# Two-layer hybrid: latent attention with gating, then an S5 state-space layer

A Trainium2 kernel in Tile, and a series of changes to it. Each change is traced through the code, then its result is given.

The kernel first projects the inputs, gate by gate, into tiles that stay in SBUF, while fp32 values are carried as a rounded `hi` part plus a `lo` remainder and multiplied by `mm3`. The attention loop then runs over 80 units, five per head: `score` fills a two-bank `sc` tile, `softmax` writes `p`, `turn` transposes it into `pth` and `ptl`, and `values` and `up_values` finish the head into `G`. The lists from `prep` build the next head's operands during the current head, and `s5_chunk` prepares state-space tables in the same loop. Later parts form the residual, run the S5 recurrence and apply the gated output. Semaphores are generated from tracked accesses, so order comes from data dependencies and from the slots of each tag.

## The inputs

The reference program's inputs, by name, type and shape:

~~~text
x: float32 [1, 512, 1024]
c: float32 [1, 1024]
ctx: float32 [1, 256, 1024]
c_ctx: float32 [1024]
w_mod: float32 [2, 1024, 3072]
b_mod: float32 [2, 3072]
ln_g: float32 [2, 1024]
ln_b: float32 [2, 1024]
mla_w_in: float32 [1, 1024, 2496]
mla_q_norm: float32 [1, 256]
mla_kv_norm: float32 [1, 128]
mla_w_uq: float32 [1, 256, 3072]
mla_w_uk: float32 [1, 128, 16, 128]
mla_w_uv: float32 [1, 128, 16, 128]
mla_w_out: float32 [1, 2048, 1024]
s5_w_in: float32 [1, 1024, 4096]
s5_lam_re: float32 [1, 2, 128, 64]
s5_lam_im: float32 [1, 2, 128, 64]
s5_log_dt: float32 [1, 2, 128]
s5_b_re: float32 [1, 2, 128, 64, 16]
s5_b_im: float32 [1, 2, 128, 64, 16]
s5_c_re: float32 [1, 2, 128, 16, 64]
s5_c_im: float32 [1, 2, 128, 16, 64]
s5_d: float32 [1, 2048]
s5_w_glu: float32 [1, 2048, 4096]
s5_b_glu: float32 [1, 4096]
s5_w_out: float32 [1, 2048, 1024]
cv_w_in: float32 [0, 1024, 6144]
cv_dw: float32 [0, 31, 2048]
cv_dw_b: float32 [0, 2048]
cv_ln_g: float32 [0, 2048]
cv_ln_b: float32 [0, 2048]
cv_w_out: float32 [0, 2048, 1024]
~~~

## The kernel

This version passes the check below. Parts that the changes do not touch are left out, as marked.

~~~python
import itertools
from contextlib import ExitStack
import concourse.bass as bass
import concourse.tile as tile
from concourse import mybir
from concourse._compat import with_exitstack
from concourse.masks import make_identity
F32 = mybir.dt.float32
F32R = mybir.dt.float32r
I32 = mybir.dt.int32
AF = mybir.ActivationFunctionType
ALU = mybir.AluOpType
AX = mybir.AxisListType
PSUM = bass.MemoryType.PSUM
DRAM = bass.MemoryType.DRAM
P = 128
D = 1024
KC = D // P
TL, TC = 512, 256
T = TL + TC
NT = T // P
HEADS = 16
SCALE = 192.0 ** -0.5
ALPHA = 4.0 ** 0.25
EPS = 1e-6
@with_exitstack
def hybrid_mla_s5(ctx, tc, I, O):
    nc = tc.nc
    def mkpool(**k):
        return tc.tile_pool(**k) if k.get("space") == DRAM else tc.tile_pool(reuse_waits="tile", **k)
    pe, dve, act, pool, sp = nc.tensor, nc.vector, nc.scalar, nc.gpsimd, nc.sync
    def f(ap):
        return ap.bitcast(F32)
    const = ctx.enter_context(mkpool(name="const", bufs=1))
    dram = ctx.enter_context(mkpool(name="dram", bufs=1, space=DRAM))
    gvs = ctx.enter_context(ExitStack())
    gv = gvs.enter_context(mkpool(name="gv", bufs=HEADS, side="right"))
    ident = const.tile([P, P], F32, name="ident")
    make_identity(nc, ident)
    ones = const.tile([P, P], F32, name="ones")
    dve.memset(ones, 1.0)
    cT = const.tile([P, KC, 2], F32, name="cT")
    sp.dma_start(out=cT, in_=I["cT"])
    sT = const.tile([P, KC, 2], F32, name="sT")
    act.activation(sT, cT, AF.Tanh, scale=0.5)
    dve.scalar_tensor_tensor(sT, sT, 1.0, cT, op0=ALU.add, op1=ALU.mult)
    dve.tensor_scalar_mul(sT, sT, 0.5)
    bmod = const.tile([P, 2, 24], F32, name="bmod")
    pool.dma_start(out=bmod, in_=I["bmod"])
    nrm = const.tile([P, 3], F32, name="nrm")
    pool.dma_start(out=nrm, in_=I["nrm"])
    def split(hi, lo, src):
        return act.copy(hi, src).ins, dve.tensor_sub(lo, src, f(hi)).ins
    def wsplit(wp, src, n=1024):
        raw = wp.tile([P, n], F32, name="wraw", bufs=2)
        sp.dma_start(out=raw, in_=src)
        hi = wp.tile([P, n], F32R, name="whi")
        lo = wp.tile([P, n], F32R, name="wlo")
        split(hi, lo, raw)
        return hi, lo
    def half_split(src, hi, lo):
        act.activation(hi, src, AF.Copy, scale=0.5)
        dve.scalar_tensor_tensor(lo, src, 0.5, f(hi), op0=ALU.mult, op1=ALU.subtract)
        return hi, lo
    def mm3(ps, lh, ll, rh, rl, first, last):
        pe.matmul(ps, lh, rh, start=first, stop=False)
        pe.matmul(ps, lh, rl, start=False, stop=False)
        pe.matmul(ps, ll, rh, start=False, stop=last)
    LC = ((0, TL), (TL, T))
    FIRST = (0, 2, 3)
    modc, gtrow = {}, {}
    def mod_steps(blocks, wt, ps, work, n):
        mps = ps.tile([P, 512], F32, name="modps", bufs=2)
        rows = work.tile([P, 512], F32, name=f"modrow{n}", bufs=1)
        loaded = {}
        def load(kc):
            loaded[kc] = [wt()[:, :512] for _ in blocks]
            for w, (layer, c0) in zip(loaded[kc], blocks):
                sp.dma_start(out=w, in_=I["w_mod"][layer, kc * P:(kc + 1) * P, c0:c0 + 512])
        def step(kc):
            for j, w in enumerate(loaded.pop(kc)):
                pe.matmul(mps[32 * j:32 * j + 2, :], sT[:, kc, :], w, start=(kc == 0), stop=(kc == KC - 1))
            if kc == KC - 1:
                dve.memset(rows, 0.0)
                for j in range(4):
                    act.copy(rows[32 * j:32 * j + 2, :], mps[32 * j:32 * j + 2, :])
        return rows, [(lambda kc=kc: load(kc), lambda kc=kc: step(kc)) for kc in range(KC)]
    def ss_blocks(layer):
        return [(layer, 512 * j) for j in range(4)]
    GT_BLOCKS = [(layer, 2048 + 512 * j) for layer in range(2) for j in range(2)]
    def mod_ss(layer, rows, ps):
        cps = ps.tile([P, 512], F32, name="mm")[:, :32].rearrange("p (b j s) -> p b j s", j=4, s=2)
        sel = ident.rearrange("p (j x) -> p j x", x=32)[:, :, 0:2]
        for b in range(4):
            pe.matmul(cps[:, b, :, :], rows[:, P * b:P * (b + 1)], sel, start=True, stop=True)
        cps = cps.rearrange("p b j s -> p j b s")
        m = const.tile([P, 16, 2], F32, name=f"modc{layer}")
        dve.tensor_tensor(m.rearrange("p (j b) s -> p j b s", b=4), cps,
                          bmod[:, layer, 0:16].rearrange("p (j b) -> p j b", b=4).unsqueeze(3).broadcast_to([P, 4, 4, 2]),
                          op=ALU.add)
        dve.tensor_scalar_add(m[:, 8:16, :], m[:, 8:16, :], 1.0)
        modc[layer] = m
    def mod_gt(rows, work):
        for layer in range(2):
            gtrow[layer] = dram.tile([2, D], F32, name=f"gtd{layer}")
        for j, (layer, c0) in enumerate(GT_BLOCKS):
            q = slice(32 * j, 32 * j + 2)
            c = slice(c0 - 2048, c0 - 1536)
            br = work.tile([P, 512], F32, name="wmod", bufs=2)
            sp.dma_start(out=br[q, :], in_=I["bgt"][layer, c].unsqueeze(0).broadcast_to([2, 512]))
            dve.tensor_add(br[q, :], br[q, :], rows[q, :])
            sp.dma_start(out=gtrow[layer][:, c], in_=br[q, :])
    def newton_rsqrt(y, t, ms):
        act.activation(y, ms, AF.Abs_reciprocal_sqrt)
        dve.tensor_mul(t, y, y)
        dve.tensor_mul(t, t, ms)
        dve.tensor_scalar(t, t, -0.5, 1.5, op0=ALU.mult, op1=ALU.add)
        dve.tensor_mul(y, y, t)
    ws, order = {}, {}
    lo_, up_ = slice(0, 64), slice(64, 128)
    G = []
    GR, NCH = 128, 32
    lamd = dram.tile([P, 5, 3, GR], F32, name="lamd")
    pind = dram.tile([8, GR, 2, P], F32, name="pind")
    pwd = dram.tile([P, 2, 8, GR], F32, name="pwd")
    ccid = dram.tile([P, 3, GR], F32, name="ccid")
    wod = [dram.tile([P, 4, 2, P], F32, name=f"wod{i}") for i in range(NCH)]
    kd = dram.tile([GR, 16, 240], F32, name="kd")
    def s5_params(take, mm):
        def slots(k):
            return take()[:, :k * GR].rearrange("p (s g) -> p s g", g=GR)
        arena = [slots(6) for _ in range(3)]
        n = [0]
        def new():
            n[0] += 1
            return arena[n[0] // 6 % 3][:, n[0] % 6, :]
        def tt(a, b, op):
            o = new()
            dve.tensor_tensor(o, a, b, op=op)
            return o
        def ts(a, s1, op0, s2=None, op1=None):
            o = new()
            if s2 is None:
                dve.tensor_scalar(o, a, s1, None, op0=op0)
            else:
                dve.tensor_scalar(o, a, s1, s2, op0=op0, op1=op1)
            return o
        def stt(a, s, b, op0, op1):
            o = new()
            dve.scalar_tensor_tensor(o, a, s, b, op0=op0, op1=op1)
            return o
        A, S, M = ALU.add, ALU.subtract, ALU.mult
        T1, T2, keep, pk = slots(6), slots(6), slots(6), slots(6)
        def hold(i, a):
            dve.tensor_copy(T1[:, i, :], a)
            return T1[:, i, :]
        MAGIC = 12582912.0
        def rnd(a):
            return ts(a, MAGIC, A, MAGIC, S)
# ... lines 160 to 267 left out
    def s5_chunk(work, mm, c, pw, cci, half, dcol, eyek):
        gs = slice(4 * c, 4 * c + 4)
        cb = work.tile([P, 4, 2, 32], F32, name="cb", bufs=2)
        sp.dma_start(out=cb, in_=I["CB"][:, gs])
        wo = work.tile([P, 4, 2, P], F32, name="wo", bufs=2)
        t1 = work.tile([P, 4, 8, 16], F32, name="wt1", bufs=1)
        t2 = work.tile([P, 4, 8, 16], F32, name="wt2", bufs=1)
        cr, ci = (cb[:, :, r, 0:16].unsqueeze(2).broadcast_to([P, 4, 8, 16]) for r in range(2))
        pr, pi = (pw[:, r, :, gs].rearrange("p j g -> p g j").unsqueeze(3).broadcast_to([P, 4, 8, 16]) for r in range(2))
        wr, wi = (wo[:, :, r, :].rearrange("p g (j c) -> p g j c", c=16) for r in range(2))
        pool.tensor_tensor(t1, cr, pr, op=ALU.mult)
        pool.tensor_tensor(t2, ci, pi, op=ALU.mult)
        pool.tensor_tensor(wr, t1, t2, op=ALU.subtract)
        pool.tensor_tensor(t1, cr, pi, op=ALU.mult)
        pool.tensor_tensor(t2, ci, pr, op=ALU.mult)
        pool.tensor_tensor(wi, t1, t2, op=ALU.add)
        sp.dma_start(out=wod[c], in_=wo)
        b1 = work.tile([P, 4, 2, 16], F32, name="b1", bufs=1)
        b2 = work.tile([P, 4, 2, 16], F32, name="b2", bufs=1)
        bb = cb[:, :, :, 16:32]
        dve.tensor_tensor(b1, bb, cci[:, 0:2, gs].rearrange("p r g -> p g r").unsqueeze(3).broadcast_to([P, 4, 2, 16]),
                          op=ALU.mult)
        dve.tensor_tensor(b2, bb[:, :, ::-1, :], cci[:, 2, gs].unsqueeze(2).unsqueeze(3).broadcast_to([P, 4, 2, 16]),
                          op=ALU.mult)
        dve.tensor_tensor(b1, b1, b2, op=ALU.add)
        bk = work.tile([P, 4, 2, 48], F32, name="bk", bufs=1)
        dve.memset(bk[:, :, :, 32:48], 0.0)
        for d in range(2):
            act.activation(bk[:, :, :, 16 * d:16 * d + 16], b1, AF.Copy, scale=half[:, d:d + 1])
        o = mm(P)
        for r in range(2):
            for q in range(4):
                pe.matmul(o[32 * q:32 * q + 32, :], bk[:, q, r, 0:32], wo[:, q, r, :], start=(r == 0), stop=False)
        for r in range(2):
            for q in range(4):
                pe.matmul(o[32 * q:32 * q + 32, 0:16], bk[:, q, r, 16:48], wo[:, q, r, 112:128],
                          start=False, stop=(r == 1))
        ks = work.tile([P, P], F32, name="ks", bufs=2)
        act.copy(ks, o)
        dve.scalar_tensor_tensor(ks[:, 0:16], eyek, dcol[:, c:c + 1], ks[:, 0:16], op0=ALU.mult, op1=ALU.add)
        for q in range(4):
            sp.dma_start(out=kd[4 * c + q, :, 112:240], in_=ks[32 * q:32 * q + 16, :])
            sp.dma_start(out=kd[4 * c + q, :, 0:112], in_=ks[32 * q + 16:32 * q + 32, 0:112])
# ... lines 311 to 313 left out
    def win_load(c, pt, bt):
        gs = slice(4 * c, 4 * c + 4)
        sp.dma_start(out=pt, in_=pind[:, gs].rearrange("i g r x -> i (g r x)").unsqueeze(1).broadcast_to([8, 16, 1024]))
        sp.dma_start(out=bt, in_=I["Bc"][:, gs].rearrange("c g r x -> c (g r x)").unsqueeze(0).broadcast_to([8, 16, 1024]))
# ... lines 318 to 326 left out
    def win_early(tables, scratch, engs, more):
        while stores:
            c, pt = stores.pop()
            wid[c] = dram.tile([P, 4, 2, P], F32, name=f"wid{c}")
# ... lines 331 to 339 left out
    with ExitStack() as ctx_:
        qkv = ctx_.enter_context(mkpool(name="qkv", bufs=1))
        cs = qkv.tile([P, 2, TL], F32, name="cs")
        K1 = qkv.tile([P, T], F32R, name="K1")
        K2 = qkv.tile([P, T], F32R, name="K2")
        Ch = qkv.tile([P, T], F32R, name="Ch")
        Cl = qkv.tile([P, T], F32R, name="Cl")
        Vh = qkv.tile([P, NT, P], F32R, name="Vh")
        Vl = qkv.tile([P, NT, P], F32R, name="Vl")
        Qh = [qkv.tile([P, T], F32R, name=f"Qh{i}") for i in range(2)]
        Ql = [qkv.tile([P, T], F32R, name=f"Ql{i}") for i in range(2)]
        ls = ctx_.enter_context(mkpool(name="l_s", bufs=1))
        def t768(dtype=F32):
            return ls.tile([P, T], dtype, name="t768", bufs=4)
        def t512():
            return ls.tile([P, 512], F32, name="wmod", bufs=2)
        lmm, lw = [None], [None]
        ropes, hd = {}, {}
        def qp(i):
            return ls.tile([P, 512], F32, name=f"modrow{i}")
        def turn_rows(dst, src):
            for i in range(8):
                sp.dma_start(out=dst[16 * i:16 * i + 16, :], in_=src[16 * (i ^ 1):16 * (i ^ 1) + 16, :])
        def stack(src, dst0, dst1, sl):
            act.copy(dst0[lo_, sl], src[lo_])
            act.copy(dst1[up_, sl], src[up_])
            dve.tensor_sub(dst0[up_, sl], src[lo_], f(dst0)[lo_, sl])
            dve.tensor_sub(dst1[lo_, sl], src[up_], f(dst1)[up_, sl])
        def rope_steps(hp):
            st = {}
            def load():
                raw = qp(0)[:, :256]
                sp.dma_start(out=raw, in_=I["uqr"][hp])
                st["w"] = lw[0]("whi"), lw[0]("wlo")
                split(*st["w"], raw)
                ropes[hp] = [(t768(F32R), ls.tile([P, TL], F32R, name=f"xp{e}", bufs=2))
                             for e in range(2)]
            def up(a, b):
                wh, wl = st["w"]
                o = lmm[0](b - a)
                for kc in range(2):
                    k = slice(kc * P, (kc + 1) * P)
                    mm3(o, wh[:, k], wl[:, k], Qh[kc][:, a:b], Ql[kc][:, a:b], kc == 0, kc == 1)
                return o
            def plain():
                load()
                (f0, _), (f1, _) = ropes[hp]
                st["q"], st["t"] = qp(1), qp(0)
                o = up(0, TL)
                act.copy(st["q"], o)
                turn_rows(st["t"], st["q"])
                stack(st["q"], f0, f1, slice(0, TL))
            def plain_ctx():
                (f0, _), (f1, _) = ropes[hp]
                stack(up(TL, T), f0, f1, slice(TL, T))
            def turned():
                (_, p0), (_, p1) = ropes[hp]
                q, t = st["q"], st["t"]
                dve.tensor_mul(q, q, cs[:, 0, :])
                dve.tensor_mul(t, t, cs[:, 1, :])
                dve.tensor_add(q, q, t)
                stack(q, p0, p1, slice(0, TL))
            return [plain, plain_ctx, turned]
        def abs_steps(h):
            st = hd.setdefault(h, {})
            def fold():
                wa = t512()
                sp.dma_start(out=wa, in_=I["absw"][h])
                st["u"] = ls.tile([P, P], F32R, name="uh", bufs=1), ls.tile([P, P], F32R, name="ul", bufs=1)
                split(*st["u"], wa[:, 384:512])
                st["a"] = ls.tile([P, 2, P], F32R, name="ah", bufs=1), ls.tile([P, 2, P], F32R, name="al", bufs=1)
                o = lmm[0](256).rearrange("p (a b) -> p a b", b=P)
                for i in range(2):
                    pe.matmul(o[:, i, :], wa[:, i * P:(i + 1) * P], wa[:, 256:384], start=True, stop=True)
                split(*st["a"], o)
                st["q"] = [ls.tile([P, T], F32R, name=n) for n in (("qd0", "qd1"), ("ckv", "kr"))[h % 2]]
            def absorb(a, b):
                ah, al = st["a"]
                qh, ql = st["q"]
                o = lmm[0](b - a)
                for kc in range(2):
                    mm3(o, ah[:, kc, :], al[:, kc, :], Qh[kc][:, a:b], Ql[kc][:, a:b], kc == 0, kc == 1)
                split(qh[:, a:b], ql[:, a:b], o)
            return [fold, lambda: absorb(0, TL), lambda: absorb(TL, T)]
        def prep(h):
            s = abs_steps(h)
            if h % 2 == 0:
                r = rope_steps(h // 2)
                return [[s[0], r[0]], [s[1]], [r[1], s[2]], [r[2]], []]
            return [[s[0]], [s[1]], [s[2]], [], []]
        with mkpool(name="in_h", bufs=KC) as hp, mkpool(name="in_w", bufs=3) as wp, \
                mkpool(name="in_p", bufs=6, space=PSUM) as ps:
            work = ls
            def mm(n=512):
                return ps.tile([P, 512], F32, name="mm")[:, :n]
            lmm[0], lw[0] = mm, lambda n: wp.tile([P, 1024], F32R, name=n)[:, :256]
            hh, hl, first = [], [], {}
            modc[0] = const.tile([P, 16, 2], F32, name="modc0")
            sel = work.tile([P, 2, 2], F32, name="sel")
            row1 = work.tile([P, 512], F32, name="modrow1", bufs=1)
            sTw = row1[:, 0:256].rearrange("p (k x) -> p k x", x=32)
            dve.memset(sTw, 0.0)
            dve.tensor_copy(sTw[:, :, 0:2], sT)
            i4 = ident.rearrange("p (j x) -> p j x", x=32)
            dve.tensor_add(sel, i4[:, 0:2, 0:2], i4[:, 2:4, 0:2])
            wtile = itertools.cycle(["G"] * 16 + ["qd0", "qd1", "ckv", "kr"] + ["G"] * 4)
            def mod_part(q):
                mps = ps.tile([P, 512], F32, name="modps", bufs=2)
                rows = work.tile([P, 512], F32, name="modrow0", bufs=1)[:, :256]
                for k0, k1 in ((0, 3), (3, 6), (6, 8)):
                    ws_ = []
                    for j in range(2):
                        n = next(wtile)
                        w = (gv if n == "G" else work).tile([P, T], F32, name=n)[:, :256 * (k1 - k0)].rearrange("p (k c) -> p k c", c=256)
                        c0 = 1024 * j + 256 * q
                        src = I["w_mod"][0, k0 * P:k1 * P, c0:c0 + 256]
                        sp.dma_start(out=w, in_=src.rearrange("(k p) c -> p k c", p=P))
                        ws_.append(w)
                    for kc in range(k0, k1):
                        for j in range(2):
                            g = 32 * (j + 2 * (kc % 2))
                            pe.matmul(mps[g:g + 32, :256], sTw[:, kc, :], ws_[j][:, kc - k0, :],
                                      start=(kc < 2), stop=(kc >= KC - 2))
                dve.tensor_copy(rows, mps[:, :256])
                cps = mps[:, 256:264].rearrange("p (b j s) -> p b j s", j=2, s=2)
                for b in range(2):
                    pe.matmul(cps[:, b], rows[:, P * b:P * (b + 1)], sel, start=True, stop=True)
                m = modc[0].rearrange("p (j b) s -> p j b s", b=8)[:, :, 2 * q:2 * q + 2]
                bias = bmod[:, 0, 0:16].rearrange("p (j b) -> p j b", b=8)[:, :, 2 * q:2 * q + 2]
                dve.tensor_tensor(m, cps.rearrange("p b j s -> p j b s"), bias.unsqueeze(3).broadcast_to([P, 2, 2, 2]),
                                  op=ALU.add)
                dve.tensor_scalar_add(m[:, 1], m[:, 1], 1.0)
            last_x = [None]
            def h_load(kc):
                xt = t768()
                last_x[0] = sp.dma_start(out=xt, in_=I["xT"][:, kc, :]).ins
                return xt
            def h_make(kc, xt):
                for s, (a, b) in enumerate(LC):
                    act.activation(xt[:, a:b], xt[:, a:b], AF.Identity, scale=modc[0][:, 8 + kc, s:s + 1],
                                   bias=modc[0][:, kc, s:s + 1])
                h1 = hp.tile([P, T], F32R, name="hh")
                h2 = hp.tile([P, T], F32R, name="hl")
# ... lines 483 to 486 left out
            def proj_mm(os, w, kcs, parts):
                wh, wl = w
                for o, (a, b) in zip(os, parts):
                    for kc in kcs:
                        k = slice(kc * P, (kc + 1) * P)
                        mm3(o, wh[:, k], wl[:, k], hh[kc][:, a:b], hl[kc][:, a:b], kc == 0, kc == KC - 1)
# ... lines 493 to 513 left out
            def rms(tiles, cols, n):
# ... lines 515 to 526 left out
                newton_rsqrt(y, t, ms)
                for v, c in zip(tiles, cols):
                    dve.scalar_tensor_tensor(v, v, nrm[:, c:c + 1], y, op0=ALU.mult, op1=ALU.mult)
            def both(dst, pss):
                for o, (a, b) in zip(pss, LC):
                    act.copy(dst[:, a:b], o)
            ckv = work.tile([P, T], F32, name="ckv", bufs=1)
            kr = work.tile([P, T], F32, name="kr", bufs=1)
            with tc.issue_after(last_x[0]):
                sp.dma_start(out=cs, in_=I["cossin"])
            both(ckv, proj(0))
            qd = []
            for i in range(2):
                q = work.tile([P, T], F32, name=f"qd{i}", bufs=1)
                both(q, proj(2 + i))
                qd.append(q)
            both(kr, proj(1))
            tmp = t768()[:, :TL]
            turn_rows(tmp, kr[:, 0:TL])
            wg = []
            def gate_w():
                if len(G) + len(wg) < HEADS:
                    wg.append(wsplit(wp, I["win0"][4 + len(G) + len(wg)]))
            def gate(m):
                w = wg.pop(0)
                G.append(gv.tile([P, T], F32, name="G"))
                gate_w()
                for a, b in LC:
                    o = mm(b - a)
                    proj_mm([o], w, range(KC), [(a, b)])
                    yield 1
                    act.activation(G[m][:, a:b], o, AF.Tanh, scale=0.5)
                    dve.scalar_tensor_tensor(G[m][:, a:b], G[m][:, a:b], 1.0, o, op0=ALU.add, op1=ALU.mult)
            gate_w()
            gate0 = gate(0)
            rms([ckv], [2], 128)
            dve.tensor_mul(kr[:, 0:TL], kr[:, 0:TL], cs[:, 0, :])
            dve.tensor_mul(tmp, tmp, cs[:, 1, :])
            dve.tensor_add(kr[:, 0:TL], kr[:, 0:TL], tmp)
            next(gate0)
            rms(qd, [0, 1], 256)
            act.copy(K1[lo_], kr[lo_])
            act.copy(K2[up_], kr[up_])
            dve.tensor_sub(K2[lo_], kr[lo_], f(K1)[lo_])
            dve.tensor_sub(K1[up_], kr[up_], f(K2)[up_])
            dve.tensor_copy(Ch, ckv)
            dve.tensor_sub(Cl, ckv, f(Ch))
            for j in range(2):
                tp = mm(384)
                for i in range(3):
                    pe.transpose(tp[:, i * P:(i + 1) * P], ckv[:, (3 * j + i) * P:(3 * j + i + 1) * P], ident)
                tp = tp.rearrange("p (a b) -> p a b", b=P)
                split(Vh[:, 3 * j:3 * j + 3, :], Vl[:, 3 * j:3 * j + 3, :], tp)
# ... lines 580 to 582 left out
            turn_ = itertools.cycle(("qd0", "qd1", "ckv", "kr", "wmod", "wmod", "t768", "t768"))
            def wt():
                n = next(turn_)
                if n == "wmod":
                    return t512()
                return t768() if n == "t768" else work.tile([P, T], F32, name=n, bufs=1)
            rows1, steps1 = mod_steps(GT_BLOCKS, wt, ps, work, 1)
            rows2, steps2 = mod_steps(ss_blocks(1), wt, ps, work, 0)
            steps = iter(steps1 + steps2)
            ends = {8: lambda: mod_gt(rows1, work), 16: lambda: mod_ss(1, rows2, ps)}
            ready, done = [], itertools.count(1)
            def mod_more():
                n = next(done)
                ends.get(n - 2, lambda: None)()
                if ready:
                    ready.pop()()
                for load, step in itertools.islice(steps, 1):
                    load()
                    ready.append(step)
            par = s5_params(lambda: gv.tile([P, T], F32, name="G"), mm)
            next(par)
            prep0 = dict(zip(range(11, HEADS), prep(0)))
            for m in range(HEADS):
                for _ in gate0 if m == 0 else gate(m):
                    mod_more()
                for fn in prep0.pop(m, ()):
                    fn()
                if m >= 1:
                    next(par, None)
                    next(par, None)
        with mkpool(name="at_s", bufs=2) as work, mkpool(name="at_p", bufs=2, space=PSUM) as ps, \
                mkpool(name="at_sc", bufs=2, space=PSUM) as ps_sc, \
                mkpool(name="at_tr", bufs=2, space=PSUM) as ps_tr:
            def mm(n=512):
                return ps.tile([P, 512], F32, name="mm")[:, :n]
            lmm[0], lw[0] = mm, lambda n: work.tile([P, 256], F32R, name=n, bufs=1)
            units = [(h, u) for h in range(HEADS) for u in range(5)]
            un = [{} for _ in units]
            def score(i):
                h, u = units[i]
                qh, ql = hd[h]["q"]
                xf, xp = ropes[h // 2][h % 2]
                half, kx, kh = (lo_, K2, K1) if h % 2 == 0 else (up_, K1, K2)
                sc = ps_sc.tile([P, 1024], F32, name="sc")
                un[i]["sc"] = sc
                for o, tt, a, b, xr in (((sc[:, 0:TL], u, 0, TL, xp), (sc[:, TL:T], u, TL, T, xf)) if u < 4 else
                                        ((sc[:, 0:TC], 4, TL, T, xf), (sc[:, 512:512 + TC], 5, TL, T, xf))):
                    ts = slice(tt * P, (tt + 1) * P)
                    pe.matmul(o, qh[:, ts], Ch[:, a:b], start=True, stop=False)
                    pe.matmul(o, qh[:, ts], Cl[:, a:b], start=False, stop=False)
                    pe.matmul(o, ql[:, ts], Ch[:, a:b], start=False, stop=False)
                    pe.matmul(o, xr[half, ts], kh[half, a:b], start=False, stop=False)
                    pe.matmul(o, xr[:, ts], kx[:, a:b], start=False, stop=True)
            def softmax(i):
                h, u = units[i]
                sc = un[i]["sc"]
                parts = [(sc[:, 0:T], 0, T)] if u < 4 else [(sc[:, 0:TC], 0, TC), (sc[:, 512:512 + TC], TC, 2 * TC)]
                p = work.tile([P, T], F32, name="p", bufs=2)
                un[i]["p"] = p
                for s, a, b in parts:
                    mx = work.tile([P, 4], F32, name="mx", bufs=6)
                    dve.reduce_max(mx[:, 0:1], s, axis=AX.X)
                    dve.tensor_scalar_mul(mx[:, 1:2], mx[:, 0:1], -SCALE)
                    act.activation(p[:, a:b], s, AF.Exp, bias=mx[:, 1:2], scale=SCALE, accum_out=mx[:, 2:3])
                    dve.reciprocal(mx[:, 3:4], mx[:, 2:3])
                    act.activation(p[:, a:b], p[:, a:b], AF.Copy, scale=mx[:, 3:4])
            def turn(i):
                h, u = units[i]
                p = un[i]["p"]
                if u in (0, 2, 4):
                    un[i]["pt"] = work.tile([P, NT, 256], F32R, name="pth"), work.tile([P, NT, 256], F32R, name="ptl")
                else:
                    un[i]["pt"] = un[i - 1]["pt"]
                pth, ptl = un[i]["pt"]
                if u < 4:
                    es = slice((u % 2) * P, (u % 2 + 1) * P)
                    todo = [([0, 1, 2], slice(0, 3), es), ([3, 4, 5], slice(3, 6), es)]
                else:
                    todo = [([0, 1], slice(0, 2), slice(0, P)), ([2, 3], slice(0, 2), slice(P, 2 * P))]
                for cols, js, es in todo:
                    tp = ps_tr.tile([P, 512], F32, name="tr")[:, :384].rearrange("p (a b) -> p a b", b=P)
                    for n, j in enumerate(cols):
                        pe.transpose(tp[:, n, :], p[:, j * P:(j + 1) * P], ident)
                    split(pth[:, js, es], ptl[:, js, es], tp[:, :len(cols), :])
            def values(i):
                h, u = units[i]
                pth, ptl = un[i]["pt"]
                nk, k0 = (NT, 0) if u < 4 else (2, 4)
                o = mm(256)
                for j in range(nk):
                    mm3(o, Vh[:, k0 + j, :], Vl[:, k0 + j, :], pth[:, j, :], ptl[:, j, :], j == 0, j == nk - 1)
                un[i]["o"] = work.tile([P, 256], F32R, name="oh"), work.tile([P, 256], F32R, name="ol")
                split(*un[i]["o"], o)
            def up_values(i):
                h, u = units[i]
                o = mm(256)
                mm3(o, *hd[h]["u"], *un[i]["o"], True, True)
                v = G[h][:, (u // 2) * 256:(u // 2 + 1) * 256]
                dve.tensor_mul(v, o, v)
                un[i].clear()
            half = work.tile([P, 2], F32, name="half", bufs=1)
            sp.dma_start(out=half, in_=I["half"])
            dcol = work.tile([P, NCH], F32, name="dcol", bufs=1)
            eyek = work.tile([P, 16], F32, name="eyek", bufs=1)
            sp.dma_start(out=dcol, in_=I["dcol"])
            sp.dma_start(out=eyek, in_=I["eyek"])
            pw = work.tile([P, 2, 8, GR], F32, name="pw", bufs=1)
            cci = work.tile([P, 3, GR], F32, name="cci", bufs=1)
            sp.dma_start(out=pw, in_=pwd)
            sp.dma_start(out=cci, in_=ccid)
            LAST = 3 * NCH // 2
            score(0)
            softmax(0)
            for i, (h, u) in enumerate(units + [(HEADS, 0), (HEADS, 0)]):
                if i + 1 < len(units) and u == 0:
                    nxt = prep(h + 1) if h + 1 < HEADS else [[]] * 5
                if i < len(units):
                    turn(i)
                if i + 1 < len(units):
                    score(i + 1)
                if i + 1 < len(units):
                    softmax(i + 1)
                if 0 <= i - 1 < len(units) and units[i - 1][1] in (1, 3, 4):
                    values(i - 1)
                if 0 <= i - 2 < len(units) and units[i - 2][1] in (1, 3, 4):
                    up_values(i - 2)
                if i + 1 < len(units):
                    for fn in nxt[u]:
                        fn()
                n_s5 = 2 * (i + 1) // 3
                if 2 * i // 3 < n_s5 <= NCH:
                    s5_chunk(work, mm, n_s5 - 1, pw, cci, half, dcol, eyek)
                if i == len(units) - 8:
                    raw = t512()
                    sp.dma_start(out=raw, in_=I["wout0"][0, :, 0:512])
                    ws[0, 0] = [ls.tile([P, 512], F32R, name=f"xp{e}", bufs=2) for e in range(2)]
                    split(*ws[0, 0], raw)
                    v_first = half_split(G[0], t768(F32R), t768(F32R))
                if i == LAST:
                    btp = work.tile([P, 2, 4, 2, P], F32, name="pw", bufs=1)
                if LAST < i < len(units) - 1 and i % 3 != 0:
                    win_early(lambda: (work.tile([P, 4, 2, P], F32, name="wo", bufs=2), btp[:, len(early) % 2]),
                              lambda: [work.tile([P, 4, P], F32, name=f"wt{k}", bufs=1) for k in (1, 2)], [pool],
                              i < len(units) - 7)
    x1d = dram.tile([TL, D], F32, name="x1d")
    lnc = const.tile([P, 2, KC], F32, name="lnc")
    sp.dma_start(out=lnc, in_=I["lnc"])
    aff = const.tile([P, 2, KC, 2], F32, name="aff")
    m1 = modc[1]
    lb = [lnc[:, i, :].unsqueeze(2).broadcast_to([P, KC, 2]) for i in range(2)]
    dve.tensor_tensor(aff[:, 0], m1[:, 8:16, :], lb[0], op=ALU.mult)
    dve.tensor_tensor(aff[:, 1], m1[:, 8:16, :], lb[1], op=ALU.mult)
    dve.tensor_tensor(aff[:, 1], aff[:, 1], m1[:, 0:8, :], op=ALU.add)
    def pools(*ps):
        es = ExitStack()
        return es, [es.enter_context(mkpool(**p)) for p in ps]
    def norm_cols(work, st):
        mv = work.tile([P, 5], F32, name="bnmv", bufs=2)
        dve.bn_aggr(mv[:, 0:2], st)
        dve.tensor_scalar_add(mv[:, 2:3], mv[:, 1:2], EPS)
        newton_rsqrt(mv[:, 3:4], mv[:, 4:5], mv[:, 2:3])
        return mv[:, 0:1], mv[:, 3:4]
    ps = ctx.enter_context(mkpool(name="ps", bufs=4, space=PSUM))
    ps2 = [ctx.enter_context(mkpool(name=f"ps2{i}", bufs=1, space=PSUM)) for i in range(2)]
    def bank():
        return ps.tile([P, 512], F32, name="mm")
    def two(i):
        return ps2[i % 2].tile([P, 2, 512], F32, name="mm2")
    def six():
        t = two(0)
        return [bank() for _ in range(4)] + [t[:, 0], t[:, 1]]
# ... lines 754 to 757 left out
    def wload(n, h):
        raw = owp.tile([P, 512], F32, name="wraw", bufs=2)
        sp.dma_start(out=raw, in_=I["wout0"][h, :, 512 * n:512 * (n + 1)])
        wh = owp.tile([P, 512], F32R, name="whi")
        wl = owp.tile([P, 512], F32R, name="wlo")
        order[n, h] = split(wh, wl, raw)
        ws[n, h] = (wh, wl)
    def out_mm(o, tt, h, n):
        ts = slice(tt * P, (tt + 1) * P)
        v = v_first if (h, n) == (0, 0) else vs[h]
        mm3(o, v[0][:, ts], v[1][:, ts], *ws[n, h], h == 0, h == HEADS - 1)
    o = six()
    wl = [(n, h) for n in range(2) for h in range(HEADS)][1:]
    def wahead(n):
        for _ in range(n):
            if wl:
                wload(*wl.pop(0))
    def values_to(n):
        for h in range(len(vs), min(n, HEADS)):
            vp = v1p if h < 8 else v2p
            with ExitStack() as es:
                for ins in order.get((0, h - 0), ()):
                    es.enter_context(tc.issue_after(ins))
                vs.append(half_split(G[h], vp.tile([P, T], F32R, name="vh"), vp.tile([P, T], F32R, name="vl")))
    wahead(2)
    values_to(2)
    def win_c(more=True):
        win_early(lambda: [wcp.tile([P, 4, 2, P], F32, name=n, bufs=3) for n in ("pt", "bt")],
                  lambda: [wcp.tile([P, 4, P], F32, name=f"t{i}") for i in range(2)], [pool, dve], more)
# ... lines 787 to 796 left out
    acc = [ap_.tile([P, 512], F32, name="acc") for _ in range(NT)]
    for tt in range(NT):
        act.copy(acc[tt], o[tt])
    def res_load(tt, n):
        c = slice(512 * n, 512 * n + 512)
        if (n, tt // 4) not in gates0:
            g = gates0[n, tt // 4] = xp.tile([P, 512], F32, name="g", bufs=2)
            sp.dma_start(out=g, in_=gtrow[0][tt // 4:tt // 4 + 1, c].broadcast_to([P, 512]))
        x = xp.tile([P, 512], F32, name="x")
# ... lines 806 to 810 left out
    for h in range(HEADS):
# ... lines 812 to 815 left out
        if h < 9:
            if h % 2:
                win_c()
            if 2 <= h < 8:
# ... lines 820 to 823 left out
                bst.append(xp.tile([P, 2, 6], F32, name="bnst", bufs=NT))
# ... lines 825 to 833 left out
    H1 = [p.tile([P, 2, KC, n], F32R, name="h1") for p, n in ((h1p, TL), (h1cp, TC))]
    GLU_ORDER = [(m, k, h) for h in range(2) for m in range(4) for k in (1, 0)]
# ... lines 836 to 840 left out
    def wnext():
        while wsrc and len(wq) < 3:
            raw = wp.tile([P, D], F32, name="wraw", bufs=2)
            wdma[0].dma_start(out=raw, in_=wsrc.pop(0))
            wh = wp.tile([P, D], F32R, name="whi")
            wl = wp.tile([P, D], F32R, name="wlo")
# ... lines 847 to 849 left out
    def proj1(w, s):
        wh, wl = w
        o = bank()[:, :(TL, TC)[s]]
        for kc in range(KC):
            k = slice(kc * P, (kc + 1) * P)
            mm3(o, wh[:, k], wl[:, k], H1[s][:, 0, kc, :], H1[s][:, 1, kc, :], kc == 0, kc == KC - 1)
        return o
    with mkpool(name="o_s", bufs=1, side="right") as work:
        def norm(tt):
# ... lines 859 to 862 left out
            z = work.tile([P, 512], F32, name="z", bufs=3)
# ... lines 864 to 875 left out
        def modulated(tt, z):
            s = tt // 4
            v = work.tile([P, KC, P], F32, name="v", bufs=2)
# ... lines 879 to 903 left out
    def win_chunk(c):
        pt = wins[c] = winp.tile([P, 4, 2, P], F32, name="pt", bufs=4)
        if c in wid:
            sp.dma_start(out=pt, in_=wid[c])
            return
        bt = winp.tile([P, 4, 2, P], F32, name="bt", bufs=1)
        win_load(c, pt, bt)
        win_make(pool, pt, bt, *(winp.tile([P, 4, P], F32, name=f"t{i}", bufs=1) for i in range(2)))
    ud = [dram.tile([8, P, 96], F32, name=f"ud{m}") for m in range(16)]
    gd = [dram.tile([P, TL], F32, name=f"gd{m}") for m in range(16)]
    stes, (stp,) = pools(dict(name="st", bufs=4))
    ST = [stp.tile([P, 2, 32, 64], F32, name="st") for _ in range(4)]
    lamt = stp.tile([P, 5, 3, GR], F32, name="lamt", bufs=1)
# ... lines 917 to 919 left out
    def u_tile(m):
# ... lines 921 to 923 left out
        ub = up.tile([P, 8, 96], F32, name="ub", bufs=1)
# ... lines 925 to 927 left out
    def u_load(m):
        us[m] = up.tile([P, 8, 96], F32, name="u", bufs=3)
        sp.dma_start(out=us[m], in_=ud[m].rearrange("i (c g) k -> (i c) (g k)", g=8))
    def s_tile(m):
        if m % 2 == 0:
            scs[m // 2] = up.tile([P, 2, 16, 32], F32, name="sc")
# ... lines 934 to 949 left out
    def lam(l, gs, tail):
        n = gs.stop - gs.start
        a = lamt[:, l, 0, gs].unsqueeze(1)
        b = lamt[:, l, 1:3, gs]
        if tail:
            return a.unsqueeze(3).broadcast_to([P, 2, n, tail]), b.unsqueeze(3).broadcast_to([P, 2, n, tail])
        return a.broadcast_to([P, 2, n]), b
    def tree(k):
        x = scs.pop(k)
        gs = slice(16 * k, 16 * k + 16)
        for l in range(5):
            n = 16 >> l
            a = up.tile([P, 2, 16, n], F32, name=f"tr{l}", bufs=1)
            b = up.tile([P, 2, 16, 16], F32, name="trb", bufs=1)[:, :, :, :n]
# ... lines 964 to 972 left out
    def recur(q, work, eng):
        st = ST[q]
        lr, li = lam(0, slice(32 * q, 32 * q + 32), 0)
        for k in range(63):
            t1 = work.tile([P, 2, 32], F32, name="rt1", bufs=4)
            t2 = work.tile([P, 2, 32], F32, name="rt2", bufs=4)
# ... lines 979 to 984 left out
    def pull(n):
        for _ in range(n):
            for r in list(rec):
                if next(r, 0) == 0:
                    rec.remove(r)
# ... lines 990 to 1018 left out
    def gg():
        return stp.tile([P, TL], F32, name="gg", bufs=1)
# ... lines 1021 to 1026 left out
    def y_load(m):
        if m % 2 == 0:
            toe[m] = toe[m + 1] = ep.tile([P, 16, P], F32, name="toe")
# ... lines 1030 to 1032 left out
        wo = [ep.tile([P, 4, 2, P], F32, name="wo", bufs=5) for _ in range(2)]
        for c in range(2):
            sp.dma_start(out=wo[c], in_=wod[2 * m + c])
        u = ep.tile([P, 8, 96], F32, name="u", bufs=3)
# ... lines 1037 to 1039 left out
    def states(m):
        sm[m] = ep.tile([P, 2, 8, 64], F32, name="sm")
        src = ST[m // 4][:, :, 8 * (m % 4):8 * (m % 4) + 8, :]
        act.copy(sm[m][lo_], src[lo_])
        act.copy(sm[m][up_], src[up_, :, :, ::-1])
    def y_tile(m):
# ... lines 1046 to 1056 left out
        if m % 2 == 0:
            ot[m // 2] = ep.tile([P, 8, 2, 64], F32, name="ot")
        dve.tensor_copy(ot[m // 2][:, :, m % 2, :].rearrange("p j (g c) -> p g j c", c=16),
                        o.rearrange("p g (j c) -> p g j c", c=16))
    V, VV = {}, []
    def gelu(n):
# ... lines 1063 to 1066 left out
        for e in range(2):
            y = o[:, :, e, :]
            t = ep.tile([P, 8, 64], F32, name="t", bufs=1)
# ... lines 1070 to 1097 left out
    for m in range(16):
# ... lines 1099 to 1108 left out
        if m % 4 == 2:
            VV.append(stp.tile([P, 4, 2, TL], F32R, name="st"))
# ... lines 1111 to 1116 left out
    ZZ = [h1p.tile([P, 8, 2, TL], F32R, name="h1"), zp.tile([P, 8, 2, TL], F32R, name="z")]
    bg = const.tile([P, 32], F32, name="bg")
    sp.dma_start(out=bg, in_=I["bglu"])
    dve.tensor_scalar_mul(bg[:, 16:32], bg[:, 16:32], 0.5)
    while GLU_ORDER:
        m, k, h = glu_mm()
        if (k, h) == (0, 1):
            g = work.tile([P, TL], F32, name="g")
            sp.dma_start(out=g, in_=gd[m])
            t = work.tile([P, TL], F32, name="t2")
# ... lines 1127 to 1134 left out
    with mkpool(name="f_s", bufs=1, side="right") as work:
        rows = {}
        for n, src in (("gt", gtrow[1][0:1, :]), ("g0", I["lnr"][0, 0:1, :]), ("b0", I["lnr"][1, 0:1, :]),
                       ("g1", I["lnr"][0, 1:2, :]), ("b1", I["lnr"][1, 1:2, :])):
            if n == "b1":
                rows[n] = stp.tile([P, 5, 3, GR], F32, name="lamt", bufs=1).rearrange("p a b c -> p (a b c)")[:, :D]
            else:
                rows[n] = work.tile([P, D], F32, name=f"row_{n}")
            sp.dma_start(out=rows[n], in_=src.broadcast_to([P, D]))
        def residual(tt):
            x = work.tile([P, D], F32, name="x1", bufs=2)
            sp.dma_start(out=x, in_=x1d[tt * P:(tt + 1) * P, :])
            pool.tensor_tensor(x, x, rows["g0"], op=ALU.mult)
            pool.tensor_tensor(x, x, rows["b0"], op=ALU.add)
            return x
# ... lines 1150 to 1152 left out
        def out_mm1(tt, m, w, ns=(0, 1)):
            ts = slice(tt * P, (tt + 1) * P)
            for n in ns:
                c = slice(512 * n, 512 * n + 512)
                mm3(o[tt][n], Z[m][0][:, ts], Z[m][1][:, ts], w[0][:, c], w[1][:, c], m == 0, m == 15)
        wlast = [stp.tile([P, 2, 2, D], F32R, name="st") for _ in range(4)]
        for m in range(8):
# ... lines 1160 to 1162 left out
            raw = wp.tile([P, D], F32, name="wraw", bufs=2)
# ... lines 1164 to 1166 left out
        for tt in range(4):
# ... lines 1168 to 1171 left out
            z = work.tile([P, D], F32, name="z", bufs=2)
# ... lines 1173 to 1176 left out
            st = work.tile([P, 2, 6], F32, name="bnst", bufs=2)
# ... lines 1178 to 1201 left out
def lay_out(inp):
    import numpy as np
    g = {k: np.asarray(v) for k, v in inp.items()}
    def ptok(a):
        n, d = a.shape
        return a.reshape(n // 8, 8, d).transpose(1, 0, 2).reshape(n, d)
    def cont(a):
        return np.ascontiguousarray(a)
    xp = np.concatenate([ptok(g["x"][0]), ptok(g["ctx"][0])], 0)
    A = {"xp": xp, "xT": cont(xp.T.reshape(KC, P, T).transpose(1, 0, 2))}
# ... lines 1212 to 1215 left out
    def mtiles(w):
        K, M = w.shape
        return w.reshape(K // P, P, M // P, P).transpose(2, 1, 0, 3).reshape(M // P, P, K)
# ... lines 1219 to 1229 left out
    def dp(a):
        return np.moveaxis(a, 2, 1).reshape(P, 128, *a.shape[3:])
# ... lines 1232 to 1258 left out
def kernel(**inputs):
# ... lines 1260 to 1264 left out
    for name, a in lay_out({k: v for k, v in inputs.items() if not k.startswith("cv_")}).items():
        a = _np.ascontiguousarray(a)
        arrays[f"in_{name}_dram"] = a
        ins[name] = nc.dram_tensor(f"in_{name}_dram", a.shape, mybir.dt.from_np(a.dtype), kind="ExternalInput").ap()
    out = nc.dram_tensor("out_0_dram", (TL, D), F32, kind="ExternalOutput").ap()
# ... lines 1270 to 1274 left out
~~~

## The check

Each version is built for the chip and then run in the instruction-level simulator with its race detector on. The run must end, and the outputs must be finite and agree with the reference within bounds. A version can fail by a data race (a PSUM bank conflict among them), a semaphore race, a deadlock, NaN or inf, wrong values, a read of memory that it has not written, or a refusal by the build. The simulator fills memory that was never written with NaN and refuses most reads of bytes that still belong to an earlier tile. Tile gives a tile its slot at its first write; tiles of one tag take their slots in the order in which the code first writes them, while other ready work may be reordered; a deadlock over slots is found when the kernel is built.

## Change 1, to the kernel above

~~~diff
--- before.py
+++ after.py
@@ -637,7 +637,7 @@
                 h, u = units[i]
                 sc = un[i]["sc"]
                 parts = [(sc[:, 0:T], 0, T)] if u < 4 else [(sc[:, 0:TC], 0, TC), (sc[:, 512:512 + TC], TC, 2 * TC)]
-                p = work.tile([P, T], F32, name="p", bufs=2)
+                p = work.tile([P, T], F32, name="p", bufs=3)
                 un[i]["p"] = p
                 for s, a, b in parts:
                     mx = work.tile([P, 4], F32, name="mx", bufs=6)
@@ -691,24 +691,27 @@
             sp.dma_start(out=pw, in_=pwd)
             sp.dma_start(out=cci, in_=ccid)
             LAST = 3 * NCH // 2
-            score(0)
-            softmax(0)
+            A = 2
+            for j in range(A):
+                score(j)
+                softmax(j)
             for i, (h, u) in enumerate(units + [(HEADS, 0), (HEADS, 0)]):
-                if i + 1 < len(units) and u == 0:
-                    nxt = prep(h + 1) if h + 1 < HEADS else [[]] * 5
+                if u == 0 and h + 1 < HEADS:
+                    nxt = prep(h + 1)
+                elif u == 0:
+                    nxt = [[]] * 5
+                if i + A < len(units):
+                    score(i + A)
                 if i < len(units):
                     turn(i)
-                if i + 1 < len(units):
-                    score(i + 1)
-                if i + 1 < len(units):
-                    softmax(i + 1)
                 if 0 <= i - 1 < len(units) and units[i - 1][1] in (1, 3, 4):
                     values(i - 1)
                 if 0 <= i - 2 < len(units) and units[i - 2][1] in (1, 3, 4):
                     up_values(i - 2)
-                if i + 1 < len(units):
-                    for fn in nxt[u]:
-                        fn()
+                for fn in nxt[u]:
+                    fn()
+                if i + A < len(units):
+                    softmax(i + A)
                 n_s5 = 2 * (i + 1) // 3
                 if 2 * i // 3 < n_s5 <= NCH:
                     s5_chunk(work, mm, n_s5 - 1, pw, cci, half, dcol, eyek)
~~~

The change makes `score` and `softmax` run two units ahead of `turn`, moves `score(i + A)` ahead of `turn(i)` and `softmax(i + A)` after the `prep` steps, and gives `p` three buffers. Two things are to be checked: whether each `sc` and `p` slot is released before unit `i + A` first writes it, and whether every `ropes` and `hd` tile that `score(i + A)` reads has been written by then.

Tag `sc` has two slots, so `score(i + A)` takes the one of unit `i`. Its readers, `dve.reduce_max` and the `AF.Exp` activation, belong to `softmax(i)`, issued two iterations before or in the `range(A)` prologue. Tag `p` has three, so `softmax(i + A)` takes that of unit `i - 1`, last read by `turn(i - 1)`. Both releases precede the new first writes.

For the operands take head 2, whose first unit is 10. `prep(2)` is made at `i = 5` and returns `[[s[0], r[0]], [s[1]], [r[1], s[2]], [r[2]], []]`. `plain` runs at 5, `plain_ctx` at 7, and `turned`, the only writer of the `xp0` and `xp1` tiles of `ropes[1]`, at 8.

`score(10)` is also issued at `i = 8`, but ahead of `for fn in nxt[u]:`. Its `qh` and `ql` were completed at 7. The matmul on `xr[half, ts]` reads `xp0` before any instruction has written that tile. Dependency tracking can only place the later write behind this read, so the matmul consumes unwritten memory.

Verdict: it reads memory that it has not written, or goes out of bounds.

Result: the version read memory that it had not written, or went out of bounds.

~~~text
RuntimeError: Attempt to read data for sbuf tensor xp0_2785 (id: 340) accessed memory that's uninitialized
~~~

## Change 2, to the kernel above

~~~diff
--- before.py
+++ after.py
@@ -425,7 +425,7 @@
             s = abs_steps(h)
             if h % 2 == 0:
                 r = rope_steps(h // 2)
-                return [[s[0], r[0]], [s[1]], [r[1], s[2]], [r[2]], []]
+                return [[s[0], r[0]], [s[1], r[1]], [s[2], r[2]], [], []]
             return [[s[0]], [s[1]], [s[2]], [], []]
         with mkpool(name="in_h", bufs=KC) as hp, mkpool(name="in_w", bufs=3) as wp, \
                 mkpool(name="in_p", bufs=6, space=PSUM) as ps:
@@ -637,7 +637,7 @@
                 h, u = units[i]
                 sc = un[i]["sc"]
                 parts = [(sc[:, 0:T], 0, T)] if u < 4 else [(sc[:, 0:TC], 0, TC), (sc[:, 512:512 + TC], TC, 2 * TC)]
-                p = work.tile([P, T], F32, name="p", bufs=2)
+                p = work.tile([P, T], F32, name="p", bufs=3)
                 un[i]["p"] = p
                 for s, a, b in parts:
                     mx = work.tile([P, 4], F32, name="mx", bufs=6)
@@ -691,24 +691,27 @@
             sp.dma_start(out=pw, in_=pwd)
             sp.dma_start(out=cci, in_=ccid)
             LAST = 3 * NCH // 2
-            score(0)
-            softmax(0)
+            A = 2
+            for j in range(A):
+                score(j)
+                softmax(j)
             for i, (h, u) in enumerate(units + [(HEADS, 0), (HEADS, 0)]):
-                if i + 1 < len(units) and u == 0:
-                    nxt = prep(h + 1) if h + 1 < HEADS else [[]] * 5
+                if u == 0 and h + 1 < HEADS:
+                    nxt = prep(h + 1)
+                elif u == 0:
+                    nxt = [[]] * 5
+                if i + A < len(units):
+                    score(i + A)
                 if i < len(units):
                     turn(i)
-                if i + 1 < len(units):
-                    score(i + 1)
-                if i + 1 < len(units):
-                    softmax(i + 1)
                 if 0 <= i - 1 < len(units) and units[i - 1][1] in (1, 3, 4):
                     values(i - 1)
                 if 0 <= i - 2 < len(units) and units[i - 2][1] in (1, 3, 4):
                     up_values(i - 2)
-                if i + 1 < len(units):
-                    for fn in nxt[u]:
-                        fn()
+                for fn in nxt[u]:
+                    fn()
+                if i + A < len(units):
+                    softmax(i + A)
                 n_s5 = 2 * (i + 1) // 3
                 if 2 * i // 3 < n_s5 <= NCH:
                     s5_chunk(work, mm, n_s5 - 1, pw, cci, half, dcol, eyek)
~~~

The change runs `score` and `softmax` two units ahead of `turn`, gives `p` three buffers, and has `prep` finish an even head's rope steps in its third list. Two things are to be checked: whether `turned` and the last `absorb` precede the next head's first `score`, and whether the `sc`, `mm` and `modrow` slots can be handed out in the new order of first writes.

For an even head `h + 1`, `prep` now returns `[[s[0], r[0]], [s[1], r[1]], [s[2], r[2]], [], []]`. `fold` and `plain` run at `i = 5h`, `absorb(0, TL)` and `plain_ctx` at `5h + 1`, `absorb(TL, T)` and `turned` at `5h + 2`. Unit `5h + 5` is scored at `5h + 3`. Odd heads place `absorb` alike, and `prep(0)` spends its lists at `m` 11 to 13. Every operand is written an iteration ahead.

`score(i + A)` takes the `sc` slot of unit `i`, last read by `softmax(i)`, issued at `i - 2` or in the prologue. `mm` uses two banks, `sc` four and `tr` two: the eight banks that the Trainium skill's PSUM page gives.

For the even head, `absorb` empties its `mm` tile into `qd0` and `qd1`, whose former contents `score(5h - 1)` last read at `5h - 3`. `plain_ctx` empties its own into tiles `plain` already holds. `turned` reads `modrow0` and `modrow1` last at `5h + 2`, eight iterations before the next `plain`. None of these slots waits on later code.

Verdict: it passes the check.

Result: the version passed the check.

## Change 3, to the kernel above

~~~diff
--- before.py
+++ after.py
@@ -425,7 +425,7 @@
             s = abs_steps(h)
             if h % 2 == 0:
                 r = rope_steps(h // 2)
-                return [[s[0], r[0]], [s[1]], [r[1], s[2]], [r[2]], []]
+                return [[s[0], r[0]], [s[1], r[1]], [s[2], r[2]], [], []]
             return [[s[0]], [s[1]], [s[2]], [], []]
         with mkpool(name="in_h", bufs=KC) as hp, mkpool(name="in_w", bufs=3) as wp, \
                 mkpool(name="in_p", bufs=6, space=PSUM) as ps:
@@ -637,7 +637,7 @@
                 h, u = units[i]
                 sc = un[i]["sc"]
                 parts = [(sc[:, 0:T], 0, T)] if u < 4 else [(sc[:, 0:TC], 0, TC), (sc[:, 512:512 + TC], TC, 2 * TC)]
-                p = work.tile([P, T], F32, name="p", bufs=2)
+                p = work.tile([P, T], F32, name="p", bufs=3)
                 un[i]["p"] = p
                 for s, a, b in parts:
                     mx = work.tile([P, 4], F32, name="mx", bufs=6)
@@ -694,14 +694,12 @@
             score(0)
             softmax(0)
             for i, (h, u) in enumerate(units + [(HEADS, 0), (HEADS, 0)]):
-                if i + 1 < len(units) and u == 0:
-                    nxt = prep(h + 1) if h + 1 < HEADS else [[]] * 5
+                if i + 1 < len(units):
+                    if u == 0:
+                        nxt = prep(h + 1) if h + 1 < HEADS else [[]] * 5
+                    score(i + 1)
                 if i < len(units):
                     turn(i)
-                if i + 1 < len(units):
-                    score(i + 1)
-                if i + 1 < len(units):
-                    softmax(i + 1)
                 if 0 <= i - 1 < len(units) and units[i - 1][1] in (1, 3, 4):
                     values(i - 1)
                 if 0 <= i - 2 < len(units) and units[i - 2][1] in (1, 3, 4):
@@ -709,6 +707,7 @@
                 if i + 1 < len(units):
                     for fn in nxt[u]:
                         fn()
+                    softmax(i + 1)
                 n_s5 = 2 * (i + 1) // 3
                 if 2 * i // 3 < n_s5 <= NCH:
                     s5_chunk(work, mm, n_s5 - 1, pw, cci, half, dcol, eyek)
~~~

The change keeps a one-unit lead but issues `score(i + 1)` before `turn(i)` and `softmax(i + 1)` after the `prep` steps, packs the rope steps into three lists, and gives `p` three buffers. Two things are to be checked: whether `plain_ctx` and `turned` find their `mm` and `modrow` tiles in the new order, and whether `score(i + 1)` gets an `sc` slot and fully written operands.

At `i = 5h`, with head `h + 1` even, `plain` fills `st["q"]` in `modrow1` and, once `split` has read `raw`, `st["t"]` in `modrow0`. `turned` reads both last at `5h + 2`, and the next `plain` comes at `5h + 10`. In the gate loop `prep(0)` begins at `m = 11`, after `mod_ss` reads `rows2` in call 18 of `mod_more`, at `m = 9`. `plain_ctx` takes its `mm` tile after that of `absorb(0, TL)`, which `split` empties into `qd0` and `qd1`; their former contents were last read by `score(5h - 1)` at `5h - 2`. `stack` empties the tile of `plain_ctx` into tiles that `plain` already holds. Both tags can be handed out.

`score(i + 1)` takes the `sc` slot of unit `i - 1`, whose reader `softmax(i - 1)` was issued at `i - 2` or in the prologue. Unit `5h + 5` is scored at `5h + 4`, two iterations after `absorb(TL, T)` and `turned`. Its slot is free and its operands are complete.

Verdict: it passes the check.

Result: the version passed the check.

## Change 4, on top of change 2

~~~diff
--- before.py
+++ after.py
@@ -637,7 +637,7 @@
                 h, u = units[i]
                 sc = un[i]["sc"]
                 parts = [(sc[:, 0:T], 0, T)] if u < 4 else [(sc[:, 0:TC], 0, TC), (sc[:, 512:512 + TC], TC, 2 * TC)]
-                p = work.tile([P, T], F32, name="p", bufs=3)
+                p = work.tile([P, T], F32, name="p", bufs=2)
                 un[i]["p"] = p
                 for s, a, b in parts:
                     mx = work.tile([P, 4], F32, name="mx", bufs=6)
~~~

The change lowers the buffers of tag `p` in `softmax` from three to two, while `softmax` keeps its lead of two units over `turn`. Two things are to be checked: whether `turn(i)` makes its last read of `p` ahead of the first write by `softmax(i + A)`, and whether `turn(i)` can obtain its `tr`, `pth` and `ptl` slots without waiting on `softmax(i + A)`.

Only `softmax(i)` and `turn(i)` touch the `p` tile of unit `i`. With two slots, `softmax(i + A)` takes that tile's slot. Iteration `i` issues `turn(i)`, then the `prep` steps, then `softmax(i + A)`. The reads in `pe.transpose(tp[:, n, :], p[:, j * P:(j + 1) * P], ident)` therefore precede the `AF.Exp` activation that first writes the new tile, and the slot release makes ScalarE wait for them.

`turn(i)` takes two `tr` tiles, whose slots are emptied by the `split` calls of `turn(i - 1)`. It takes new `pth` and `ptl` tiles at `u` 0, 2 and 4. At `5h + 2` they reuse the slots that `values(5h - 1)` read at `5h`; at `5h + 4` those that `values(5h + 1)` read at `5h + 2`; at `5h + 5` those that `values(5h + 3)` read at `5h + 4`.

All of these readers stand in earlier iterations and use `p` tiles of units below `i`. `turn(i)` needs nothing from `softmax(i + A)`, so the wait runs one way only.

Verdict: it passes the check.

Result: the version passed the check.

## Change 5, on top of change 3

~~~diff
--- before.py
+++ after.py
@@ -69,22 +69,25 @@
     LC = ((0, TL), (TL, T))
     FIRST = (0, 2, 3)
     modc, gtrow = {}, {}
-    def mod_steps(blocks, wt, ps, work, n):
-        mps = ps.tile([P, 512], F32, name="modps", bufs=2)
-        rows = work.tile([P, 512], F32, name=f"modrow{n}", bufs=1)
+    def mod_steps(blocks, work, ls, mm, sTw):
+        rows = work.tile([P, 512], F32, name="mrow", bufs=1)
         loaded = {}
-        def load(kc):
-            loaded[kc] = [wt()[:, :512] for _ in blocks]
-            for w, (layer, c0) in zip(loaded[kc], blocks):
-                sp.dma_start(out=w, in_=I["w_mod"][layer, kc * P:(kc + 1) * P, c0:c0 + 512])
-        def step(kc):
-            for j, w in enumerate(loaded.pop(kc)):
-                pe.matmul(mps[32 * j:32 * j + 2, :], sT[:, kc, :], w, start=(kc == 0), stop=(kc == KC - 1))
-            if kc == KC - 1:
-                dve.memset(rows, 0.0)
-                for j in range(4):
-                    act.copy(rows[32 * j:32 * j + 2, :], mps[32 * j:32 * j + 2, :])
-        return rows, [(lambda kc=kc: load(kc), lambda kc=kc: step(kc)) for kc in range(KC)]
+        def load(k0):
+            for kc in range(k0, k0 + 2):
+                loaded[kc] = [ls.tile([P, 512], F32, name="wmod", bufs=2) if (2, kc, j) == (2, k0 + 1, 3) else
+                              work.tile([P, 512], F32, name="mw", bufs=min(4 * 2, 7)) for j in range(4)]
+                for w, (layer, c0) in zip(loaded[kc], blocks):
+                    sp.dma_start(out=w, in_=I["w_mod"][layer, kc * P:(kc + 1) * P, c0:c0 + 512])
+        def step(k0):
+            mps = mm()
+            for kc in range(k0, k0 + 2):
+                for j, w in enumerate(loaded.pop(kc)):
+                    pe.matmul(mps[32 * j:32 * j + 32, :], sTw[:, kc, :], w, start=(kc == k0), stop=(kc == k0 + 2 - 1))
+            if k0 == 0:
+                act.copy(rows, mps)
+            else:
+                dve.tensor_add(rows, rows, mps)
+        return rows, [(lambda kc=kc: load(kc), lambda kc=kc: step(kc)) for kc in range(0, KC, 2)]
     def ss_blocks(layer):
         return [(layer, 512 * j) for j in range(4)]
     GT_BLOCKS = [(layer, 2048 + 512 * j) for layer in range(2) for j in range(2)]
@@ -580,31 +583,12 @@
             for i in range(2):
                 dve.tensor_copy(Qh[i], qd[i])
                 dve.tensor_sub(Ql[i], qd[i], f(Qh[i]))
-            turn_ = itertools.cycle(("qd0", "qd1", "ckv", "kr", "wmod", "wmod", "t768", "t768"))
-            def wt():
-                n = next(turn_)
-                if n == "wmod":
-                    return t512()
-                return t768() if n == "t768" else work.tile([P, T], F32, name=n, bufs=1)
-            rows1, steps1 = mod_steps(GT_BLOCKS, wt, ps, work, 1)
-            rows2, steps2 = mod_steps(ss_blocks(1), wt, ps, work, 0)
-            steps = iter(steps1 + steps2)
-            ends = {8: lambda: mod_gt(rows1, work), 16: lambda: mod_ss(1, rows2, ps)}
-            ready, done = [], itertools.count(1)
-            def mod_more():
-                n = next(done)
-                ends.get(n - 2, lambda: None)()
-                if ready:
-                    ready.pop()()
-                for load, step in itertools.islice(steps, 1):
-                    load()
-                    ready.append(step)
             par = s5_params(lambda: gv.tile([P, T], F32, name="G"), mm)
             next(par)
             prep0 = dict(zip(range(11, HEADS), prep(0)))
             for m in range(HEADS):
                 for _ in gate0 if m == 0 else gate(m):
-                    mod_more()
+                    pass
                 for fn in prep0.pop(m, ()):
                     fn()
                 if m >= 1:
@@ -637,7 +621,7 @@
                 h, u = units[i]
                 sc = un[i]["sc"]
                 parts = [(sc[:, 0:T], 0, T)] if u < 4 else [(sc[:, 0:TC], 0, TC), (sc[:, 512:512 + TC], TC, 2 * TC)]
-                p = work.tile([P, T], F32, name="p", bufs=3)
+                p = work.tile([P, T], F32, name="p", bufs=2)
                 un[i]["p"] = p
                 for s, a, b in parts:
                     mx = work.tile([P, 4], F32, name="mx", bufs=6)
@@ -691,6 +675,18 @@
             sp.dma_start(out=pw, in_=pwd)
             sp.dma_start(out=cci, in_=ccid)
             LAST = 3 * NCH // 2
+            sTw = work.tile([P, KC, 32], F32, name="sTw", bufs=1)
+            dve.memset(sTw, 0.0)
+            dve.tensor_copy(sTw[:, :, 0:2], sT)
+            def mod_rest():
+                for blocks, end in ((GT_BLOCKS, lambda r: mod_gt(r, ls)), (ss_blocks(1), lambda r: mod_ss(1, r, ps))):
+                    rows, steps = mod_steps(blocks, work, ls, mm, sTw)
+                    for load, step in steps:
+                        load()
+                        yield 1
+                        step()
+                    end(rows)
+            rest = mod_rest()
             score(0)
             softmax(0)
             for i, (h, u) in enumerate(units + [(HEADS, 0), (HEADS, 0)]):
@@ -711,6 +707,8 @@
                 n_s5 = 2 * (i + 1) // 3
                 if 2 * i // 3 < n_s5 <= NCH:
                     s5_chunk(work, mm, n_s5 - 1, pw, cci, half, dcol, eyek)
+                if i >= 3 and (i - 3) % 8 == 0:
+                    next(rest, None)
                 if i == len(units) - 8:
                     raw = t512()
                     sp.dma_start(out=raw, in_=I["wout0"][0, :, 0:512])
~~~

The change moves the remaining modulation matmuls from the gate loop into the attention loop, summing two-`kc` groups into `mrow` with weights in `mw` and `wmod`, and gives `p` two buffers. Two things are to be checked: whether `rows` holds the complete sum before `mod_gt` and `mod_ss` read it, and whether `fold` and `load` always get `wmod` slots given the first-write order of `wmod` and `mm`.

Each group's matmuls write `mps[32 * j:32 * j + 32, :]` for four `j`, covering 128 partitions. `step(0)` copies `mps` into `rows`, and `step(2)`, `step(4)` and `step(6)` add to it. `end(rows)` follows the fourth `step`, so `mod_gt` and `mod_ss` read a complete sum.

Tag `wmod` has two slots. `fold` of head 1 takes one at `i = 0` and keeps it until `split(*st["u"], wa[:, 384:512])`, which needs the single `uh` slot. Head 0 holds that slot until `up_values(4)`, at `i = 6`. The first `load` takes the other `wmod` slot at `i = 3`, for `kc = 1` and `j = 3`; its reader, `step(0)`, stands at `i = 11`.

`fold` of head 2, at `i = 5`, finds both taken. Its `wa` load waits, and so does the matmul that first writes its `mm` tile. Tiles of `mm` are first written in code order, so those of `up_values(4)` and `step(0)` must follow it. Neither holder can release its `wmod` slot, and the build meets a deadlock.

Verdict: it deadlocks.

Result: the version deadlocked.

~~~text
DeadlockException: Deadlock detected!
Tile uh_2111 (needed by I-2113, InstTensorCopy from kernel.py::53) is waiting for a slot of tag 'uh' (without tag= or offset=, a tile's tag is its name) of pool 'l_s' (bufs=1); all of that tag's slots are held by uh_1719.
Tile wmod_2533 (needed by I-2534, InstDMACopy from kernel.py::410) is waiting for a slot of tag 'wmod' (without tag= or offset=, a tile's tag is its name) of pool 'l_s' (bufs=2); all of that tag's slots are held by wmod_2109, wmod_2385.
Tile mw_3169 (needed by I-3173, InstDMACopy from kernel.py::80) is waiting for a slot of tag 'mw' (without tag= or offset=, a tile's tag is its name) of pool 'at_s' (bufs=7); all of that tag's slots are held by mw_2374, mw_2375, mw_2376, mw_2377, mw_2382, mw_2383, mw_2384.
[cut]
~~~
